# A change to a kernel

A Trainium2 kernel in Tile. Each change is traced through the code before it is run; then its result is given, and at the end why.

## The inputs

From the reference program:

~~~python
D_MODEL = 1024
BATCH = 1
SEQ = 1024
DEPTH = 2
N_MIXERS = 2
N_A = (DEPTH + N_MIXERS - 1) // N_MIXERS
N_B = DEPTH // N_MIXERS
RWKV_HEAD = 64
RWKV_HEADS = D_MODEL // RWKV_HEAD
D_DECAY_LORA = max(32, int(round(1.8 * D_MODEL ** 0.5 / 32)) * 32)
D_AAA_LORA = max(32, int(round(1.8 * D_MODEL ** 0.5 / 32)) * 32)
D_MV_LORA = max(32, int(round(1.3 * D_MODEL ** 0.5 / 32)) * 32)
D_GATE_LORA = max(32, int(round(0.6 * D_MODEL ** 0.8 / 32)) * 32)
GN_EPS = RWKV_HEAD * 1e-5
ATT_HEADS = 16
ATT_HEAD_DIM = D_MODEL // ATT_HEADS
KV_LATENT = 128
IDX_HEADS = 8
IDX_DIM = 64
TOPK_MAX = 256
TOPK_DIV = 4
Q_BLOCK = 128
DSA_PROJ = ATT_HEADS * ATT_HEAD_DIM + KV_LATENT + IDX_HEADS * IDX_DIM + IDX_DIM + IDX_HEADS
REL_BUCKETS = 32
REL_MAX_DIST = 128
FFN_HIDDEN = -(-8 * D_MODEL // (3 * 256)) * 256
DEEPNORM_ALPHA = (2 * DEPTH) ** 0.25
DEEPNORM_BETA = (8 * DEPTH) ** -0.25
LN_EPS = 1e-5
kernel_name = 'hybrid_rwkv7_dsa_deepnorm_adaln'
~~~

The reference program's inputs, by name, type and shape:

~~~text
x: float32 [1, 1024, 1024]
c: float32 [1, 1024]
ada_w: float32 [2, 1024, 6144]
ada_b: float32 [2, 6144]
ln_g: float32 [2, 2, 1024]
ln_b: float32 [2, 2, 1024]
ffn_w_in: float32 [2, 1024, 5632]
ffn_w_out: float32 [2, 2816, 1024]
rwkv_mu: float32 [1, 6, 1024]
rwkv_w_rkv: float32 [1, 3, 1024, 1024]
rwkv_w0: float32 [1, 1024]
rwkv_w1: float32 [1, 1024, 64]
rwkv_w2: float32 [1, 64, 1024]
rwkv_a0: float32 [1, 1024]
rwkv_a1: float32 [1, 1024, 64]
rwkv_a2: float32 [1, 64, 1024]
rwkv_v0: float32 [0, 1024]
rwkv_v1: float32 [0, 1024, 32]
rwkv_v2: float32 [0, 32, 1024]
rwkv_g1: float32 [1, 1024, 160]
rwkv_g2: float32 [1, 160, 1024]
rwkv_k_k: float32 [1, 1024]
rwkv_k_a: float32 [1, 1024]
rwkv_r_k: float32 [1, 16, 64]
rwkv_lnx_g: float32 [1, 1024]
rwkv_lnx_b: float32 [1, 1024]
rwkv_w_out: float32 [1, 1024, 1024]
dsa_w_in: float32 [1, 1024, 1736]
dsa_kv_norm: float32 [1, 128]
dsa_w_uk: float32 [1, 16, 64, 128]
dsa_w_uv: float32 [1, 16, 128, 64]
dsa_w_out: float32 [1, 1024, 1024]
rel_bias: float32 [32, 16]
~~~

## The kernel

This version passes the check below. Parts that the changes do not touch are left out, as marked.

~~~python
import math
from contextlib import ExitStack
import numpy as np
import concourse.bass as bass
import concourse.tile as tile
from concourse import mybir
from concourse._compat import with_exitstack
F32 = mybir.dt.float32
F32R = mybir.dt.float32r
BF16 = mybir.dt.bfloat16
I32 = mybir.dt.int32
I16 = mybir.dt.int16
AF = mybir.ActivationFunctionType
OP = mybir.AluOpType
AX = mybir.AxisListType
PSUM = bass.MemoryType.PSUM
P = 128
T = 1024
D = 1024
KT = D // P
HN = 512
NTT = HN // P
FH = 2816
FT = FH // P
LAG = 2
KAPPA = math.exp(-0.5)
ALPHA = 4.0 ** 0.25
LN_EPS = 1e-5
GN_EPS = 64e-5
RMS_EPS = 1e-6
NEG = -1.0e30
LOWEST = -3.0e38
TOPK = 256
C_ID, C_CEN, C_M, C_M64, C_RST, C_CS, C_CN, C_BLK, C_E4 = 0, 128, 256, 512, 576, 640, 768, 896, 1024
C_ALL = 1025
def constants():
    a = np.zeros((P, C_ALL), np.float32)
    p = np.arange(P)
    a[:, C_ID:C_ID + P] = np.eye(P)
    a[:, C_CEN:C_CEN + P] = np.eye(P) - (p[:, None] // 64 == p[None, :] // 64) / 64.0
    s, t = p % 64, np.arange(64)
    for e in range(2):
        krow = (p // 64) != e
        a[:, C_M + e * 64:C_M + e * 64 + 64] = (s[:, None] < t[None, :]) & krow[:, None]
        a[:, C_M + 128 + e * 64:C_M + 192 + e * 64] = s[:, None] <= t[None, :]
    a[:, C_M64:C_M64 + 64] = s[:, None] > t[None, :]
    a[:, C_RST:C_RST + 64] = (t != 0)[None, :]
    a[:, C_CS:C_CS + P] = np.where(p[None, :] <= p[:, None], 0.0, LOWEST)
    a[:, C_CN:C_CN + P] = np.where(p[None, :] <= p[:, None], 0.0, NEG)
    a[:, C_BLK:C_BLK + P] = p[:, None] // 64 == p[None, :] // 64
    a[0:P:32, C_E4] = 1.0
    oh = np.zeros((32, 384), np.float32)
    for i in range(384):
        n = 255 - i
        if 0 <= n <= 127:
            if n < 16:
                bk = n
            else:
                bk = min(31, 16 + int(np.float32(np.log(np.float32(n / 16.0))) / math.log(8.0) * 16))
            oh[bk, i] += 1.0
            oh[31, i] -= 1.0
    return a, oh
def dap(ap, off, dims):
    return bass.AP(tensor=ap.tensor, offset=ap.offset + off, ap=[list(d) for d in dims])
@with_exitstack
def trunk(ctx, tc, a, out):
    nc = tc.nc
    S = ctx.enter_context
    def pool(st, name, bufs=1, space=None, side=None):
        kw = {} if space is None else {"space": space}
        if side:
            kw["side"] = side
        return st.enter_context(tc.tile_pool(name=name, bufs=bufs, reuse_waits="tile", **kw))
    cp = pool(ctx, "const")
    wp = pool(ctx, "w")
    cur = []
    def banks(st, name, **bufs):
        cur.append((pool(st, name, space=PSUM), bufs))
        st.callback(cur.pop)
    def psx(tag):
        p, bufs = cur[-1]
        return p.tile([P, 512], F32, tag=tag, bufs=bufs[tag], name="ps" + tag)
    psg, pst, psu = (lambda: psx("g")), (lambda: psx("t")), (lambda: psx("u"))
    quad = lambda: [psg(), psg(), psg(), psx("x")]
    mm = nc.tensor.matmul
    V = nc.vector
    A = nc.scalar
    G = nc.gpsimd
    dma = nc.sync.dma_start
    def act(o, i, f=AF.Identity, **kw):
        return A.activation(o, i, f, **kw)
    lastv = [None]
    def sub(eng, lo, x, hi):
        i = eng.tensor_tensor(lo, x, hi.bitcast(F32), op=OP.subtract)
        if eng is V:
            lastv[0] = i
    def hilo(hi, lo, x, eng=G):
        V.tensor_scalar(hi, x, 1.0, None, op0=OP.mult)
        sub(eng, lo, x, hi)
    def gmul(o, x, y):
        G.tensor_tensor(o, x, y, op=OP.mult)
    cst = cp.tile([P, C_ALL], F32, name="cst")
    dma(cst, a["cst"])
    ident = cst[:, C_ID:C_ID + P]
    e4 = cst[:, C_E4:C_E4 + 1]
    NV1, NV2 = 104, 112
    vf = cp.tile([P, NV1 + NV2 + 48], F32, name="vf")
    modf = cp.tile([P, 2, 48], F32, name="modf")
    sa = ExitStack()
    banks(sa, "psA", t=2, u=1, g=2, l=3)
    with ExitStack() as st:
        p0 = pool(st, "p0")
        r1 = p0.tile([P, P], F32, name="r1")
        r2 = p0.tile([P, P], F32, name="r2")
        r3 = p0.tile([P, P], F32, name="r3")
        n = 0
        for nm in ("rwkv_mu", "rwkv_w0", "rwkv_a0", "rwkv_k_k", "rwkv_k_a", "rwkv_r_k", "rwkv_lnx_g", "rwkv_lnx_b"):
            k = 48 if nm == "rwkv_mu" else 8
            if nm in ("rwkv_lnx_g", "rwkv_lnx_b"):
                for b in range(2):
                    dma(r1[n:n + k, 64 * b:64 * b + 64], dap(a[nm], P * b, [[256, 4], [64, 2], [1, 64]]))
            else:
                dma(r1[n:n + k, :], dap(a[nm], 0, [[P, k], [1, P]]))
            n += k
        dma(r2[0:32, :], dap(a["ln_g"], 0, [[P, 32], [1, P]]))
        dma(r2[32:64, :], dap(a["ln_b"], 0, [[P, 32], [1, P]]))
        dma(r2[64:112, :], dap(a["ada_b"], 0, [[P, 48], [1, P]]))
        dma(r3[0:48, :], dap(a["ada_b"], 6 * D, [[P, 48], [1, P]]))
        c8 = p0.tile([8, P], F32, name="c8")
        dma(c8, dap(a["c"], 0, [[P, 8], [1, P]]))
        s8 = p0.tile([8, P], F32, name="s8")
        act(s8, c8, AF.Silu)
        pt = pst()
        nc.tensor.transpose(pt[:, 0:NV1], r1[:NV1, :], ident[:NV1, :NV1])
        nc.tensor.transpose(pt[:, NV1:NV1 + NV2], r2[:NV2, :], ident[:NV2, :NV2])
        nc.tensor.transpose(pt[:, NV1 + NV2:NV1 + NV2 + 48], r3[:48, :], ident[:48, :48])
        nc.tensor.transpose(pt[:, 264:272], s8, ident[:8, :8])
        V.tensor_copy(vf, pt[:, 0:264])
        csr = cp.tile([P, 8, 32], F32, name="csr")
        V.tensor_copy(csr, pt[:, 264:272, None].to_broadcast([P, 8, 32]))
    mu = vf[:, 0:48]
    w0, a0, kkv, kav, rkv, lxg, lxb = (vf[:, 48 + 8 * i:56 + 8 * i] for i in range(7))
    lng = lambda l, s: vf[:, NV1 + (2 * l + s) * 8:NV1 + (2 * l + s) * 8 + 8]
    lnb = lambda l, s: vf[:, NV1 + 32 + (2 * l + s) * 8:NV1 + 40 + (2 * l + s) * 8]
    adb = [vf[:, NV1 + 64:NV1 + 112], vf[:, NV1 + 112:NV1 + 160]]
    ommu = cp.tile([P, 48], F32, name="ommu")
    V.tensor_scalar(ommu, mu, -1.0, 1.0, op0=OP.mult, op1=OP.add)
    omka = cp.tile([P, 8], F32, name="omka")
    V.tensor_scalar(omka, kav, -1.0, 1.0, op0=OP.mult, op1=OP.add)
    ones = cp.tile([P, 1], F32, name="ones")
    V.memset(ones, 1.0)
    mhalf = cp.tile([P, 8], F32, name="mhalf")
    V.memset(mhalf, -0.5)
    gne = cp.tile([P, 1], F32, name="gne")
    V.memset(gne, GN_EPS)
    blk = cst[:, C_BLK:C_BLK + P]
    low = [V, V, G]
    def wst():
        return wp.tile([P, 1024], F32, tag="wst", bufs=3, name="wst")
    def split(st, n=1024, step=512):
        hi, lo = [], []
        for c in range(0, n, step):
            m = min(step, n - c)
            h_ = wp.tile([P, 512], F32R, tag="whi", bufs=6, name="whi")
            l_ = wp.tile([P, 512], F32R, tag="wlo", bufs=6, name="wlo")
            A.copy(h_[:, :m], st[:, c:c + m])
            sub(low[0], l_[:, :m], st[:, c:c + m], h_[:, :m])
            low.append(low.pop(0))
            hi.append(h_)
            lo.append(l_)
        return hi, lo
    def wcols(w, off, ld, ncol=P):
        st = wst()
        dma(st[:, :KT * ncol].rearrange("p (k n) -> p k n", n=ncol), dap(w, off, [[ld, P], [P * ld, KT], [1, ncol]]))
        kp = 512 // ncol
        hi, lo = split(st, KT * ncol, kp * ncol)
        v = lambda t: [t[k // kp][:, k % kp * ncol:k % kp * ncol + ncol] for k in range(KT)]
        return v(hi), v(lo)
    def wrows(w, k0, nk, col, ld, perm=False):
        st = wst()
        st3 = st[:, :nk * 512].rearrange("p (k n) -> p k n", n=512)
        if perm:
            for b in range(2):
                dma(st3[64 * b:64 * b + 64], dap(w, (k0 + b) * P * ld + col, [[ld, 64], [64 * ld, 2], [1, 512]]))
        else:
            dma(st3, dap(w, k0 * P * ld + col, [[ld, P], [P * ld, nk], [1, 512]]))
        hi, lo = split(st, nk * 512)
        return hi, lo
    def mm3(o, lh, ll, rh, rl, first, last):
        mm(o, lh, rh, start=first, stop=False)
        mm(o, lh, rl, start=False, stop=False)
        mm(o, ll, rh, start=False, stop=last)
    bank = ["g"]
    def proj_fm(w, off, ld, xhi, xlo, ncol=P, c=slice(0, 512)):
        wh, wl = wcols(w, off, ld, ncol)
        o = psx(bank[0])
        for k in range(KT):
            mm3(o[:ncol, c], wh[k], wl[k], xhi[k][:, c], xlo[k][:, c], k == 0, k == KT - 1)
        return o
    modd = [tc.dram_tile([48, P], F32, name=f"modd{l}") for l in range(2)]
    def ada(l, j0, j1, stage, tmp):
        for j in range(j0, j1):
            o = psx("l")
            for k2 in range(4):
                st = stage()
                dma(st.rearrange("p (k n) -> p k n", n=512),
                    dap(a["ada_w"], l * D * 6 * D + 2 * k2 * P * 6 * D + j * 512, [[6 * D, P], [P * 6 * D, 2], [1, 512]]))
                for i in range(2):
                    k = 2 * k2 + i
                    q = 32 * (k % 4)
                    mm(o[q:q + 32, :], csr[:, k, :], st[:, i * 512:i * 512 + 512], start=k < 4, stop=k >= 4,
                       skip_group_check=True)
                if k2 < 3:
                    yield
            pm = tmp()
            A.copy(pm, o)
            mp = pst()
            for i in range(4):
                mm(mp[:, i:i + 1], pm[:, i * P:(i + 1) * P], e4, start=i == 0, stop=True, skip_group_check=True)
            V.tensor_tensor(modf[:, l, j * 4:j * 4 + 4], mp[:, 0:4], adb[l][:, j * 4:j * 4 + 4], op=OP.add)
            yield
    def take(gen, n=1000):
        for _ in range(n):
            if next(gen, gen) is gen:
                return
    es = [slice(0, 64), slice(64, 128)]
    def weave(ga, na, gb, nb):
        ia = ib = 0
        while ga or gb:
            if ga and (not gb or ia * nb <= ib * na):
                ia += 1
                ga = None if next(ga, ga) is ga else ga
            else:
                ib += 1
                gb = None if next(gb, gb) is gb else gb
# ... lines 236 to 251 left out
    def ada_done(l, tmp):
        pt = pst()
        nc.tensor.transpose(pt[:48, :P], modf[:, l, :], ident)
        r = tmp()[:48, :P]
        V.tensor_copy(r, pt[:48, :P])
        dma(modd[l], r)
    hsc = cp.tile([P, 4, 8], F32, name="hsc")
    hbi = cp.tile([P, 4, 8], F32, name="hbi")
    def hin_vec(l, s):
        i = 2 * l + s
        sh = modf[:, l, 24 * s:24 * s + 8]
        sc = modf[:, l, 24 * s + 8:24 * s + 16]
        if i == 0:
            V.tensor_scalar(hsc[:, 0, :], sc, 1.0, None, op0=OP.add)
            V.tensor_copy(hbi[:, 0, :], sh)
        else:
            pl, p_s = (i - 1) // 2, (i - 1) % 2
            V.scalar_tensor_tensor(hsc[:, i, :], sc, 1.0, lng(pl, p_s), op0=OP.add, op1=OP.mult)
            V.scalar_tensor_tensor(hbi[:, i, :], sc, 1.0, lnb(pl, p_s), op0=OP.add, op1=OP.mult)
            V.tensor_tensor(hbi[:, i, :], hbi[:, i, :], sh, op=OP.add)
    BW = 384
    bsd = tc.dram_tile([16, P * (BW + 1)], F32, name="bsd")
    def bias_table():
        st = wst()
        rb_, oh_, gr = st[0:32, 0:16], st[0:32, 128:512], st[0:16, 512:896]
        dma(rb_, a["rel_bias"])
        dma(oh_, a["onehot"])
        o = pst()
        mm(o[:16, 0:BW], rb_, oh_, start=True, stop=True)
        V.tensor_copy(gr, o[:16, 0:BW])
        dma(bsd.rearrange("h (q i) -> h q i", i=BW + 1)[:, :, 0:BW], gr[:, None, :].to_broadcast([16, P, BW]))
    with ExitStack() as st:
        ta = pool(st, "ada0")
        take(ada(0, 0, 4, lambda: ta.tile([P, D], F32, tag="ast", bufs=12, name="ast"),
                 lambda: ta.tile([P, 512], F32, tag="pm", bufs=2, name="pm")))
    hin_vec(0, 0)
    zd = [[tc.dram_tile([HN, D], F32, name=f"z{i}_{h}") for h in range(2)] for i in range(3)]
    bkd = [tc.dram_tile([P, KT, 2, HN], F32, name=f"bkd{h}") for h in range(2)]
    vad = [tc.dram_tile([P, 3, KT, HN], F32, name=f"var{h}") for h in range(2)]
    nsd = [tc.dram_tile([KT, P, HN], F32, name=f"nsd{h}") for h in range(2)]
    tsd = [tc.dram_tile([128, 64, 64], F32, name=f"tsd{h}") for h in range(2)]
    t1d = [tc.dram_tile([128, 32, 32], F32, name=f"t1d{h}") for h in range(2)]
    sgd = [tc.dram_tile([160, HN], F32, name=f"sgd{h}") for h in range(2)]
    bod = [tc.dram_tile([P, KT, HN], F32, name=f"bod{h}") for h in range(2)]
    g2d = tc.dram_tile([160, D], F32, name="g2d")
    for e in range(2):
        for b in range(2):
            dma(dap(g2d, e * P + b * 64, [[D, 160], [256, 4], [1, 64]]), dap(a["rwkv_g2"], e * 64 + b * P, [[D, 160], [256, 4], [1, 64]]))
    f1 = cp.tile([P, KT, 16], F32, name="f1")
    f2 = cp.tile([P, KT, 16], F32, name="f2")
    hcar = cp.tile([P, KT], F32, name="hcar")
    def ptile(p1, tag="tmp", bufs=7):
        return p1.tile([P, HN], F32, tag=tag, bufs=bufs, name=tag)
    def mixer(hf, p1, h):
        def mix(m, ft):
            t = ptile(p1)
            act(t, h[ft][:, 1:513], scale=ommu[:, m * 8 + ft:m * 8 + ft + 1])
            V.scalar_tensor_tensor(t, h[ft][:, 0:512], mu[:, m * 8 + ft:m * 8 + ft + 1], t, op0=OP.mult, op1=OP.add)
            return t
        return mix
    def rwkv_head(hf, p1, res):
        h = [p1.tile([P, 513], F32, tag="h", bufs=8, name="h") for _ in range(KT)]
        for ft in range(KT):
            if hf == 0:
                V.memset(h[ft][:, 0:1], 0.0)
            else:
                V.tensor_copy(h[ft][:, 0:1], hcar[:, ft:ft + 1])
        for tt in range(NTT):
            xt = wst()
            dma(xt, a["x"][0, hf * HN + tt * P:hf * HN + tt * P + P, :])
            for q in range(2):
                pt = pst()
                for i in range(4):
                    ft = q * 4 + i
                    nc.tensor.transpose(pt[:, i * P:(i + 1) * P], xt[:, ft * P:(ft + 1) * P], ident)
                for i in range(4):
                    ft = q * 4 + i
                    ho, hi_ = h[ft][:, 1 + tt * P:1 + (tt + 1) * P], pt[:, i * P:(i + 1) * P]
                    if q == 0:
                        act(ho, hi_, scale=hsc[:, 0, ft:ft + 1], bias=hbi[:, 0, ft:ft + 1])
                    else:
                        V.tensor_scalar(ho, hi_, hsc[:, 0, ft:ft + 1], hbi[:, 0, ft:ft + 1], op0=OP.mult, op1=OP.add)
            yield
        if hf == 0:
            for ft in range(KT):
                V.tensor_copy(hcar[:, ft:ft + 1], h[ft][:, 512:513])
        mix = mixer(hf, p1, h)
        lr = lambda: p1.tile([P, 1024], F32, tag="lr", bufs=2, name="lr")
        wa = lr().rearrange("p (k n) -> p k n", n=128)
        dma(wa[:, :, 0:64], dap(a["rwkv_w1"], 0, [[64, P], [64 * P, KT], [1, 64]]))
        dma(wa[:, :, 64:128], dap(a["rwkv_a1"], 0, [[64, P], [64 * P, KT], [1, 64]]))
        ga = lr().rearrange("p (k n) -> p k n", n=128)
        dma(ga, dap(a["rwkv_g1"], 0, [[160, P], [160 * P, KT], [1, 128]]))
        gb_ = p1.tile([P, KT, 32], F32, tag="lr2", name="lr2")
        dma(gb_, dap(a["rwkv_g1"], 128, [[160, P], [160 * P, KT], [1, 32]]))
        pa, pg, pg2 = psx("l"), psx("l"), psx("l")
        for ft in range(KT):
            f, l = ft == 0, ft == KT - 1
            xw, xa, xg = mix(3, ft), mix(4, ft), mix(5, ft)
            mm(pa[0:64, :], wa[:, ft, 0:64], xw, start=f, stop=l, skip_group_check=True)
            mm(pa[64:128, :], wa[:, ft, 64:128], xa, start=f, stop=l, skip_group_check=True)
            mm(pg, ga[:, ft, :], xg, start=f, stop=l)
            mm(pg2[:32, :], gb_[:, ft, :], xg, start=f, stop=l)
            if ft % 2 == 1:
                yield
        tw = ptile(p1, "tw", 1)
        act(tw[0:64, :], pa[0:64, :], AF.Tanh)
        A.copy(tw[64:128, :], pa[64:128, :])
        for src, r0, n in ((pg, 0, 128), (pg2, 128, 32)):
            t = ptile(p1)
            act(t[:n, :], src[:n, :], AF.Sigmoid)
            dma(sgd[hf][r0:r0 + n, :], t[:n, :])
        w2 = lr()
        dma(w2[0:64, :], a["rwkv_w2"][0])
        dma(w2[64:128, :], a["rwkv_a2"][0])
        res += [h, tw, w2]
        yield
    def rwkv_proj(hf, p1, head, between, betweenv):
        tmp = lambda tag="tmp", bufs=7: ptile(p1, tag, bufs)
        h, tw, w2 = head
        mix = mixer(hf, p1, h)
        def mix2(m):
            hi, lo = [], []
            for ft in range(KT):
                t = mix(m, ft)
                hi.append(p1.tile([P, HN], F32R, tag="xs", bufs=20, name="xs"))
                lo.append(p1.tile([P, HN], F32R, tag="xs", bufs=20, name="xs"))
                hilo(hi[ft], lo[ft], t, V if ft % 3 == 2 else G)
            return hi, lo
        dd, av = [], []
        rstb = cst[:, None, C_RST:C_RST + 64].to_broadcast([P, 8, 64])
        rst = tmp("rst", 1)
        V.tensor_copy(rst.rearrange("p (c t) -> p c t", t=64), rstb)
        def low_rank_out():
            for ft in range(KT):
                o = psg()
                mm(o, w2[0:64, ft * P:(ft + 1) * P], tw[0:64, :], start=True, stop=True)
                sg = tmp()
                act(sg, o, AF.Sigmoid, bias=w0[:, ft:ft + 1])
                o = psg()
                mm(o, w2[64:128, ft * P:(ft + 1) * P], tw[64:128, :], start=True, stop=True)
                av.append(p1.tile([P, HN], F32, tag="ak", bufs=16, name="av"))
                act(av[ft], o, AF.Sigmoid, bias=a0[:, ft:ft + 1])
                cs = tmp()
                V.tensor_tensor_scan(cs, rst, sg, 0.0, op0=OP.mult, op1=OP.add)
                c3 = cs.rearrange("p (c t) -> p c t", t=64)
                d = p1.tile([P, 8, 65], F32, tag="d", bufs=8, name="d")
                V.tensor_tensor(d[:, :, 1:65], c3, c3[:, :, 31:32].to_broadcast([P, 8, 64]), op=OP.subtract)
                V.tensor_scalar(d[:, :, 0], c3[:, :, 31], -1.0, None, op0=OP.mult)
                dd.append(d)
        def spill(arr, t):
            if arr in "bk":
                for e in range(2):
                    dma(bkd[hf][64 * e:64 * e + 64, spill.ft, "bk".index(arr) ^ e, :], t[64 * e:64 * e + 64, :])
            else:
                dma(vad[hf][:, "var".index(arr), spill.ft, :], t)
        v3 = lambda t: t.rearrange("p (c t) -> p c t", t=64)
        xh, xl = mix2(1)
        low_rank_out()
        kt, rn = [], []
        def k_rest(ft):
            spill.ft = ft
            kkn = rn[ft]
            act(kkn, kkn, AF.Ln)
            act(kkn, kkn, AF.Exp, scale=-0.5)
            em = p1.tile([P, 8, 65], F32, tag="em", bufs=2, name="em")
            act(em, dd[ft], AF.Exp, scale=KAPPA)
            act(dd[ft], dd[ft], AF.Exp, scale=-KAPPA)
            V.tensor_copy(f1[:, ft, hf * 8:hf * 8 + 8], dd[ft][:, :, 64])
            V.tensor_copy(f2[:, ft, hf * 8:hf * 8 + 8], em[:, :, 0])
            V.scalar_tensor_tensor(kkn, kt[ft], kkv[:, ft:ft + 1], kkn, op0=OP.mult, op1=OP.mult)
            at = tmp("sp", 4)
            V.scalar_tensor_tensor(v3(at), v3(kkn), -1.0, dd[ft][:, :, 0:64], op0=OP.mult, op1=OP.mult)
            spill("a", at)
            V.tensor_tensor(kkn, kkn, av[ft], op=OP.mult)
            bt = tmp("sp", 4)
            V.tensor_tensor(v3(bt), v3(kkn), em[:, :, 1:65], op=OP.mult)
            spill("b", bt)
            G.tensor_scalar(av[ft], av[ft], kav[:, ft:ft + 1], omka[:, ft:ft + 1], op0=OP.mult, op1=OP.add)
            gmul(kt[ft], kt[ft], av[ft])
            k2 = tmp("sp", 4)
            gmul(v3(k2), v3(kt[ft]), em[:, :, 1:65])
            spill("k", k2)
            en = tmp("en", 2)
            for e in range(2):
                r0 = 64 * e
                o = pst()
                for c in range(8):
                    mm(o[r0:r0 + 64, c * 64:c * 64 + 64], at[r0:r0 + 64, c * 64:c * 64 + 64],
                       bt[r0:r0 + 64, c * 64:c * 64 + 64], start=c == 0, stop=True, skip_group_check=True)
                V.tensor_tensor(v3(en)[r0:r0 + 64], v3(o)[r0:r0 + 64],
                                cst[r0:r0 + 64, None, C_M64:C_M64 + 64].to_broadcast([64, 8, 64]), op=OP.mult)
            dma(nsd[hf][ft], en)
        for ft in range(KT):
            o = proj_fm(a["rwkv_w_rkv"], D * D + ft * P, D, xh, xl)
            kt.append(p1.tile([P, HN], F32, tag="ak", bufs=16, name="kt"))
            A.copy(kt[ft], o)
            sq = tmp()
            act(sq, o, AF.Square, scale=kkv[:, ft:ft + 1])
            o = psu()
            mm(o, blk, sq, start=True, stop=True)
            rn.append(tmp())
            V.tensor_scalar(rn[ft], o, 1e-24, None, op0=OP.max)
            between(ft)
            if ft >= LAG:
                k_rest(ft - LAG)
        for ft in range(KT - LAG, KT):
            k_rest(ft)
        xh, xl = mix2(2)
        for ft in range(KT):
            o = proj_fm(a["rwkv_w_rkv"], 2 * D * D + ft * P, D, xh, xl)
            vt = tmp("sp", 4)
            A.copy(vt, o)
            spill.ft = ft
            spill("v", vt)
            betweenv(ft)
        xh, xl = mix2(0)
        for ft in range(KT):
            spill.ft = ft
            vt = tmp()
            dma(vt, vad[hf][:, 0, ft, :])
            o = proj_fm(a["rwkv_w_rkv"], ft * P, D, xh, xl)
            rt = tmp("sp", 4)
            V.tensor_tensor(v3(rt), v3(o), dd[ft][:, :, 1:65], op=OP.mult)
            spill("r", rt)
            rk = tmp()
            V.scalar_tensor_tensor(rk, o, rkv[:, ft:ft + 1], kt[ft], op0=OP.mult, op1=OP.mult)
            o = psu()
            mm(o, blk, rk, start=True, stop=True)
            V.tensor_tensor(vt, vt, o, op=OP.mult)
            for e in range(2):
                dma(bod[hf][64 * (ft % 2):64 * (ft % 2) + 64, ft // 2 * 2 + e, :], vt[64 * e:64 * e + 64, :])
            between(8 + ft)
        between(16)
    def tinv_dve(hf, tp):
        for b in range(2):
            n_ = tp.tile([P, 32, 32], F32, tag="tn", name="tn")
            x_ = tp.tile([P, 32, 32], F32, tag="tx", name="tx")
            for c in range(8):
                dma(n_[16 * c:16 * c + 16], dap(nsd[hf], b * (32 * HN + 32) + c * 64, [[64 * HN, 16], [HN, 32], [1, 32]]))
            V.memset(x_, 0.0)
            V.memset(x_.rearrange("p a b -> p (a b)")[:, 0:1024:33], 1.0)
            for s in range(31):
                m = 31 - s
                t_ = tp.tile([P, 256], F32, tag="tt", bufs=1, name="tt")
                tv = t_[:, :m * (s + 1)].rearrange("p (t j) -> p t j", j=s + 1)
                V.tensor_tensor(tv, n_[:, s + 1:32, s, None].to_broadcast([P, m, s + 1]),
                                x_[:, s, None, 0:s + 1].to_broadcast([P, m, s + 1]), op=OP.mult)
                V.tensor_tensor(x_[:, s + 1:32, 0:s + 1], x_[:, s + 1:32, 0:s + 1], tv, op=OP.add)
                yield
            if b == 0:
                dma(t1d[hf], x_)
            xt = tp.tile([P, 32, 32], F32, tag="tn", name="tn")
            V.tensor_copy(xt, x_.rearrange("p t j -> p j t"))
            dma(dap(tsd[hf], b * (32 * 64 + 32), [[4096, P], [64, 32], [1, 32]]), xt)
            yield
    def tinv_merge(hf, g, tp):
        n1, t1, t2 = (tp.tile([P, 8, 32], F32, tag=f"m{i}", name=f"m{i}") for i in range(3))
        qs = [slice(32 * q, 32 * q + 32) for q in range(4)]
        for q in range(4):
            uq = g * 32 + q * 8
            dma(n1[qs[q]], dap(nsd[hf], (uq % 16 * 64 + 32) * HN + uq // 16 * 64, [[HN, 32], [64 * HN, 8], [1, 32]]))
            dma(t1[qs[q]], dap(t1d[hf], uq * 1024, [[32, 32], [1024, 8], [1, 32]]))
            dma(t2[qs[q]], dap(tsd[hf], uq * 4096 + 32 * 64 + 32, [[64, 32], [4096, 8], [1, 32]]))
        for lh in (n1, t1):
            r_ = tp.tile([P, 8, 32], F32, tag="mr", bufs=2, name="mr")
            for q in range(4):
                o = pst()
                for u in range(8):
                    mm(o[qs[q], u * 32:u * 32 + 32], lh[qs[q], u, :], t2[qs[q], u, :], start=True, stop=True)
                A.copy(r_[qs[q]].rearrange("p a b -> p (a b)"), o[qs[q], :256])
            t2 = r_
        for q in range(4):
            dma(dap(tsd[hf], (g * 32 + q * 8) * 4096 + 32, [[64, 32], [4096, 8], [1, 32]]), r_[qs[q]])
    with ExitStack() as st:
        zp = pool(st, "zp")
        zz = zp.tile([P, 1024], F32, name="zz")
        V.memset(zz, 0.0)
        for hf in range(2):
            dma(dap(tsd[hf], 32 * 64, [[4096, P], [64, 32], [1, 32]]), zz.rearrange("p (a b) -> p a b", b=32))
    with ExitStack() as st:
        tpA = pool(st, "tinvA")
        p1 = pool(st, "proj")
        heads = [[], []]
        hg = [rwkv_head(hf, p1, heads[hf]) for hf in range(2)]
        ti = [tinv_dve(hf, tpA) for hf in range(2)]
        tmp_ = lambda: ptile(p1)
        ad = ada(0, 4, 12, wst, tmp_)
        def betweenv(i):
            take(ti[1], 4)
            if i % 2:
                tinv_merge(0, i // 2, tpA)
        def between0(i):
            if i == 0:
                bias_table()
            if i < 8:
                take(ad, 2)
            if 8 <= i < 16:
                take(hg[1], 1)
        def between1(i):
            if i < 8:
                take(ti[0], 9)
                take(ad, 2)
            elif i == 8:
                take(ad)
                ada_done(0, tmp_)
                hin_vec(0, 1)
            elif i < 16:
                take(ti[1], 9)
            else:
                take(ti[1])
        take(hg[0])
        rwkv_proj(0, p1, heads[0], between0, lambda i: take(ti[0], 0))
        take(hg[1])
        low[:] = [V, G]
        rwkv_proj(1, p1, heads[1], between1, betweenv)
    sa.close()
    low[:] = [V, V, G]
    sb = ExitStack()
    banks(sb, "psB", t=2, u=2, g=2, o=2)
    gbp = pool(ctx, "gb")
    def ln_tiles(l, s, big):
        g = gbp.tile([P, D], F32, tag="G", name="G")
        dma(g, dap(modd[l], (24 * s + 16) * P, [[0, P], [1, D]]))
        if 2 * l + s == 0:
            return g, None, None
        i = 2 * l + s - 1
        lg, lb = big(), big()
        dma(lg, dap(a["ln_g"], i * D, [[0, P], [1, D]]))
        dma(lb, dap(a["ln_b"], i * D, [[0, P], [1, D]]))
        V.tensor_scalar(lg, lg, ALPHA, None, op0=OP.mult)
        V.tensor_scalar(lb, lb, ALPHA, None, op0=OP.mult)
        return g, lg, lb
    def resid(l, s, hf, tt, lnt, r=None):
        held = r is not None
        if not held:
            r = rp[0].tile([P, D], F32, tag="R", bufs=2 if l + s == 0 else 4, name="R")
        i = 2 * l + s
        if i == 0:
            dma(r, a["x"][0, hf * HN + tt * P:hf * HN + tt * P + P, :])
            V.tensor_scalar(r, r, ALPHA, None, op0=OP.mult)
        else:
            if not held:
                dma(r, zd[i - 1][hf][tt * P:tt * P + P, :])
            G.tensor_tensor(r, r, lnt[1], op=OP.mult)
            G.tensor_tensor(r, r, lnt[2], op=OP.add)
        return r
    def evac_y(r, o, n, lnt, tp):
        t = tp()
        V.scalar_tensor_tensor(t, lnt[0][:, n * 512:n * 512 + 512], 1.0, o, op0=OP.add, op1=OP.mult)
        V.tensor_tensor(r[:, n * 512:n * 512 + 512], r[:, n * 512:n * 512 + 512], t, op=OP.add)
    def layernorm(l, s, hf, tt, r, tp):
        st6 = tp.tile([P, 2, 6], F32, tag="st6", bufs=2, name="st6")
        for n in range(2):
            V.bn_stats(st6[:, n, :], r[:, n * 512:n * 512 + 512])
        mv = tp.tile([P, 4], F32, tag="mv", bufs=2, name="mv")
        V.bn_aggr(mv[:, 0:2], st6)
        V.tensor_scalar(mv[:, 1:2], mv[:, 1:2], LN_EPS, None, op0=OP.add)
        G.tensor_tensor(mv[:, 2:3], mv[:, 1:2], mhalf[:, 0:1], op=OP.pow)
        V.scalar_tensor_tensor(mv[:, 3:4], mv[:, 0:1], -1.0, mv[:, 2:3], op0=OP.mult, op1=OP.mult)
        act(r, r, scale=mv[:, 2:3], bias=mv[:, 3:4])
        i = 2 * l + s
        if i == 2:
            pass
        elif i < 3:
            dma(zd[i][hf][tt * P:tt * P + P, :], r)
        else:
            V.tensor_tensor(r, r, fin[0], op=OP.mult)
            V.tensor_tensor(r, r, fin[1], op=OP.add)
            dma(out[0, hf * HN + tt * P:hf * HN + tt * P + P, :], r)
    fin = []
    def out_pair(w, l, s, hf, q, xh, xl, c, lnt, rr, tp, bk, perm=False):
        c = [slice(c + i * P, c + i * P + P) for i in range(2)]
        for n in range(2):
            o = [psx(b) for b in bk[n]]
            for k2 in range(KT // 2):
                wh, wl = wrows(w, 2 * k2, 2, n * 512, D, perm)
                for i in range(2):
                    for j in range(2):
                        k = 2 * k2 + j
                        mm3(o[i], xh[k][:, c[i]], xl[k][:, c[i]], wh[j], wl[j], k == 0, k == KT - 1)
                yield
            for i in range(2):
                evac_y(rr[2 * q + i], o[i], n, lnt, lambda: tp.tile([P, 512], F32, tag="yt", bufs=2, name="yt"))
        for i in range(2):
            layernorm(l, s, hf, 2 * q + i, rr[2 * q + i], tp)
        yield
    def hint():
        return hp.tile([P, HN], F32R, tag="hin", bufs=16, name="hin")
    def big():
        return bp.tile([P, D], F32, tag="z4", bufs=8, name="z4")
    def hin_prep(i, hf, zt=None):
        if zt is None:
            zt = []
            for tt in range(NTT):
                zt.append(big())
                dma(zt[tt], zd[i - 1][hf][tt * P:tt * P + P, :])
        hi, lo = [], []
        for ft in range(KT):
            pt = pst()
            for tt in range(NTT):
                nc.tensor.transpose(pt[:, tt * P:tt * P + P], zt[tt][:, ft * P:ft * P + P], ident)
            t = bp.tile([P, HN], F32, tag="hf32", bufs=2, name="hf32")
            hi.append(hint())
            lo.append(hint())
            act(hi[ft], pt, scale=hsc[:, i, ft:ft + 1], bias=hbi[:, i, ft:ft + 1])
            V.tensor_scalar(t, pt, hsc[:, i, ft:ft + 1], hbi[:, i, ft:ft + 1], op0=OP.mult, op1=OP.add)
            V.tensor_tensor(lo[ft], t, hi[ft].bitcast(F32), op=OP.subtract)
        return hi, lo
    def hin_pair(i, q, zt, hi, lo):
        for f0 in range(0, KT, 2):
            pt = pst()
            for f in range(2):
                for j in range(2):
                    nc.tensor.transpose(pt[:, (2 * f + j) * P:(2 * f + j + 1) * P], zt[2 * q + j][:, (f0 + f) * P:(f0 + f + 1) * P], ident)
            for f in range(2):
                ft, c, o = f0 + f, slice(q * 256, q * 256 + 256), pt[:, f * 256:f * 256 + 256]
                t = bp.tile([P, HN], F32, tag="hf32", bufs=2, name="hf32")[:, 0:256]
                act(hi[ft][:, c], o, scale=hsc[:, i, ft:ft + 1], bias=hbi[:, i, ft:ft + 1])
                V.tensor_scalar(t, o, hsc[:, i, ft:ft + 1], hbi[:, i, ft:ft + 1], op0=OP.mult, op1=OP.add)
                V.tensor_tensor(lo[ft][:, c], t, hi[ft][:, c].bitcast(F32), op=OP.subtract)
    with ExitStack() as st:
        p2 = pool(st, "heads", side="right")
        sc = ExitStack()
        pc = pool(sc, "core")
        rp = [p2]
        yq_tile = lambda: p2.tile([P, KT, 256], F32, tag="yq", bufs=2, name="yq")
        yqs = {0: yq_tile()}
        ct = [(pc.tile([P, KT, 2, 64], F32, name=f"ctbk{i}"), pc.tile([P, KT, 64], F32, name=f"ctv{i}"),
               pc.tile([P, 2, KT, 2, 64], F32, name=f"ctar{i}")) for i in range(2)]
        ttp = [pc.tile([P, KT, 2, 64], F32, name=f"ttp{i}") for i in range(2)]
        uv = [pc.tile([P, 2, KT, 64], F32, name=f"uv{i}") for i in range(2)]
        for i in range(2):
            V.memset(ct[i][2][64:128, :, :, 0, :], 0.0)
            V.memset(ct[i][2][0:64, :, :, 1, :], 0.0)
            G.memset(ttp[i], 0.0)
            G.memset(uv[i], 0.0)
        s_cur = pc.tile([P, KT, 64], F32, tag="S", bufs=2, name="S")
        V.memset(s_cur, 0.0)
        mask2 = cst[:, None, C_M:C_M + 256].to_broadcast([P, 2, 256])
        def load_chunk(hf, c):
            (cbk, cv, car), tt_ = ct[c % 2], ttp[c % 2]
            t = slice(c * 64, c * 64 + 64)
            fl = lambda v: v.rearrange("p a f t -> p (a f) t")
            dma(fl(cbk), fl(bkd[hf][:, :, :, t]))
            dma(cv, vad[hf][:, 0, :, t])
            for e in range(2):
                dma(fl(car[64 * e:64 * e + 64, :, :, e, :]), fl(vad[hf][64 * e:64 * e + 64, 1:3, :, t]))
            for e in range(2):
                last = dma(tt_[64 * e:64 * e + 64, :, e, :], dap(tsd[hf], (c * 16 + e) * 4096, [[64, 64], [2 * 4096, KT], [1, 64]]))
            return last
        def pre_chunk(hf, c):
            (cbk, cv, car), w_ = ct[c % 2], uv[c % 2]
            g1 = []
            for p in range(0, KT, 2):
                o = psg()
                for i in range(2):
                    for e in range(2):
                        mm(o.rearrange("p (i x e t) -> p i x e t", i=2, x=2, e=2)[:, i, :, e, :],
                           cbk[:, p + i].rearrange("p a t -> p (a t)"), car[:, :, p + i, e, :], start=True, stop=True)
                g = pc.tile([P, 2, 256], F32, tag="g1", bufs=8, name="g1")
                V.tensor_tensor(g, o.rearrange("p (a x) -> p a x", x=256), mask2, op=OP.mult)
                g1.append(g)
            bk = []
            for p in range(0, KT, 4):
                o = pst()
                for i in range(4):
                    nc.tensor.transpose(o[:, i * P:i * P + P], cbk[:, p + i].rearrange("p a t -> p (a t)"), ident)
                b = pc.tile([P, 4, 2, 64], F32, tag="bk", bufs=4, name="bk")
                A.copy(b.rearrange("p a e j -> p (a e j)"), o)
                bk.append(b)
            o = pst()
            for p in range(KT):
                for e in range(2):
                    r0 = 64 * (1 - e)
# ... lines 727 to 732 left out
        def chain_chunk(hf, c, g1, bk, yq, state):
# ... lines 734 to 744 left out
            zs = pc.tile([P, KT, 64], F32, tag="zs", bufs=2, name="zs")
# ... lines 746 to 753 left out
            if gc < 15:
# ... lines 755 to 758 left out
                s_new = pc.tile([P, KT, 64], F32, tag="S", bufs=2, name="S")
                fac = pc.tile([P, KT], F32, tag="fac", bufs=2, name="fac")
# ... lines 761 to 773 left out
        def norm(o, y3):
            sq = p2.tile([P, KT, 64], F32, tag="sq", bufs=1, name="sq")
            act(sq.rearrange("p a i -> p (a i)"), o, AF.Square)
            rv = p2.tile([P, KT], F32, tag="rv", bufs=2, name="rv")
# ... lines 778 to 780 left out
            yn = p2.tile([P, KT, 64], F32, tag="yn", bufs=1, name="yn")
# ... lines 782 to 786 left out
        def post_q(hf, q, yq, oh, ol):
            t0 = q * 256
            sg = p2.tile([P, 256], F32, tag="sg", bufs=2, name="sg")
            sg2 = p2.tile([32, 256], F32, tag="sg2", bufs=1, name="sg2")
# ... lines 791 to 796 left out
            for ft in range(KT):
                if ft % 2 == 0:
                    bo = p2.tile([P, 2, 256], F32, tag="bo", bufs=3, name="bo")
# ... lines 800 to 803 left out
                r2 = p2.tile([P, 256], F32, tag="r2", bufs=2, name="r2")
                V.scalar_tensor_tensor(r2, yq[:, ft, :], lxg[:, ft:ft + 1], bo[:, ft % 2, :], op0=OP.mult, op1=OP.add)
                V.scalar_tensor_tensor(r2, r2, lxb[:, ft:ft + 1], o, op0=OP.add, op1=OP.mult)
                oh.append(p2.tile([P, 256], F32R, tag="oq", bufs=16, name="oq"))
                ol.append(p2.tile([P, 256], F32R, tag="oq", bufs=16, name="oq"))
# ... lines 809 to 812 left out
        def tail(hf, q, yq):
            oh, ol = [], []
            yield from post_q(hf, q, yq, oh, ol)
            if q == 0:
                lnt[hf] = ln_tiles(0, 0, None)
            rr = {2 * q + i: resid(0, 0, hf, 2 * q + i, lnt[hf]) for i in range(2)}
            yield from out_pair(a["rwkv_w_out"], 0, 0, hf, q, oh, ol, 0, lnt[hf], rr, p2, ("oo", "oo"), True)
# ... lines 820 to 822 left out
        def back(n=1, keep=0):
            with tc.issue_after(gate[0].ins):
                for _ in range(n):
                    while len(bg) > keep and next(bg[0], bg) is bg:
                        bg.pop(0)
# ... lines 828 to 831 left out
        for gc in range(17):
# ... lines 833 to 841 left out
            if gc == 16:
# ... lines 843 to 846 left out
                zt = [rz.tile([P, D], F32, tag="R", bufs=4, name="R") for _ in range(NTT)]
# ... lines 848 to 868 left out
    FG = ((0, 8), (8, 15), (15, 22))
    NPAIR = 5
    def ffn(l, hfs, zt, step=lambda gate: None, x=None, pairs=False):
        with ExitStack() as st:
            tp = pool(st, f"ffn{l}{hfs[0]}")
            yt = lambda: tp.tile([P, 512], F32, tag="yt", bufs=2, name="yt")
            win, wo = a["ffn_w_in"], a["ffn_w_out"]
            bi, bo_ = l * D * 2 * FH, l * FH * D
            def gate_up(j, c, h_, l_):
                og = proj_fm(win, bi + j * P, 2 * FH, *x, c=c)
                sl = tp.tile([P, HN], F32, tag="sl", bufs=2, name="sl")
                act(sl[:, c], og[:, c], AF.Silu)
                ou = proj_fm(win, bi + FH + j * P, 2 * FH, *x, c=c)
                V.tensor_tensor(sl[:, c], sl[:, c], ou[:, c], op=OP.mult)
                hilo(h_[:, c], l_[:, c], sl[:, c], V)
            for hf in hfs:
                for g, (j0, j1) in enumerate(FG):
                    hh, hl = [], []
                    hid = lambda: tp.tile([P, HN], F32R, tag="hid", bufs=16, name="hid")
# ... lines 888 to 940 left out
    LDW = 1736
# ... lines 942 to 945 left out
    with kw:
        ak = pool(kw, "attkeep")
        ckvh = ak.tile([P, 8, P], F32R, name="ckvh")
        ckvl = ak.tile([P, 8, P], F32R, name="ckvl")
        ckh = ak.tile([P, T], F32R, name="ckh")
        ckl = ak.tile([P, T], F32R, name="ckl")
        msk = {}
        for b in range(2, 8):
            msk[b] = ak.tile([P, (b + 1) * P], F32, name=f"sc{b}")
        msk[0] = cst[:, C_CN:C_CN + P]
        msk[1] = ak.tile([P, 256], F32, name="mk1")
        V.memset(msk[1][:, 0:128], 0.0)
        V.tensor_copy(msk[1][:, 128:256], cst[:, C_CN:C_CN + P])
        EV = (9, 3)
        def dsa_proj(hf, tp, kih, kil, kvn, step):
            xh, xl = hin_prep(2, hf)
            dt = lambda: tp.tile([P, HN], F32, tag="dt", bufs=3, name="dt")
# ... lines 963 to 969 left out
            wt = tp.tile([P, HN], F32, tag="wt", name="wt")
# ... lines 971 to 974 left out
            wix = tp.tile([P, 32], F32, tag="wix", bufs=2, name="wix")
            V.tensor_copy(wix, pt[:, 0:32])
            qi = []
            for i in range(4):
                o = proj_fm(win, 1152 + i * P, LDW, xh, xl)
                h_ = tp.tile([P, HN], F32R, tag="qi", bufs=8, name="qi")
                l_ = tp.tile([P, HN], F32R, tag="qi", bufs=8, name="qi")
# ... lines 982 to 984 left out
            def latent():
# ... lines 986 to 991 left out
                st_ = tp.tile([P, 12], F32, tag="rms", bufs=2, name="rms")
                jk = tp.tile([P, P], F32, tag="jk", bufs=2, name="jk")
# ... lines 994 to 1009 left out
            def query(ft):
                o = proj_fm(win, ft * P, LDW, xh, xl)
                t = dt()
                A.copy(t, o)
                dma(qd[hf][ft], t)
                step(t)
# ... lines 1016 to 1018 left out
            for b in range(hf * 4, hf * 4 + 4):
# ... lines 1020 to 1024 left out
                for h in range(8):
# ... lines 1026 to 1030 left out
                    for s0, s1 in zip(cut, cut[1:]):
                        o = psg()
                        mm3(o[:, :s1 - s0], qh, ql, kih[r0:r0 + 64, s0:s1], kil[r0:r0 + 64, s0:s1], True, True)
                        rl = tp.tile([P, 512], F32, tag="rl", bufs=3, name="rl")
# ... lines 1035 to 1047 left out
        def topk(hf):
            bl = [b for b in range(hf * 4, hf * 4 + 4) if b >= 2]
            n = len(bl)
            key, fl, cd, gi = (ak.tile([P, n], I32, tag=f"{nm}{hf}", name=nm) for nm in ("key", "fl", "cd", "gi"))
            ct_ = ak.tile([P, n], F32, tag=f"ct{hf}", name="ct_")
# ... lines 1053 to 1069 left out
            def count(src):
                for i, b in enumerate(bl):
                    w = (b + 1) * P
                    V.tensor_scalar(jb[:, :w], src[i], cf[:, i:i + 1], 0.0, op0=OP.is_ge, op1=OP.add, accum_out=ct_[:, i:i + 1])
# ... lines 1074 to 1107 left out
        def hook(gen, per=1, first=True):
            if first:
                next(gen)
            def step(gate):
                with tc.issue_after(lastv[0].ins):
                    take(gen, per)
            return step
        def attention(hf):
            with ExitStack() as st:
# ... lines 1117 to 1119 left out
                def load_q(p):
                    q = tp.tile([P, HN], F32, tag="at", bufs=1, name="at")
                    dma(q, qd[hf][p])
                    qh = tp.tile([P, HN], F32R, tag="qh", bufs=2, name="qh")
                    ql = tp.tile([P, HN], F32R, tag="ql", bufs=2, name="ql")
                    hilo(qh, ql, q)
                    return qh, ql
                def finish(p, rb, oT):
                    rbf = rb.rearrange("p a b -> p (a b)")
                    V.tensor_tensor(rbf, rbf, oT, op=OP.mult)
                    oh.append(hint())
                    ol.append(hint())
                    hilo(oh[p], ol[p], rbf)
                q_, end = load_q(0), None
                for p in range(KT):
                    qh, ql = q_
                    uk = tp.tile([P, P], F32, tag="uk", bufs=1, name="uk")
                    dma(uk, dap(a["dsa_w_uk"], p * P * P, [[P, P], [1, P]]))
                    ukh = tp.tile([P, P], F32R, tag="ukh", bufs=2, name="ukh")
                    ukl = tp.tile([P, P], F32R, tag="ukl", bufs=2, name="ukl")
                    A.copy(ukh, uk)
                    V.tensor_tensor(ukl, uk, ukh.bitcast(F32), op=OP.subtract)
                    uvw = tp.tile([P, 2, 64], F32, tag="uvw", bufs=2, name="uvw")
                    dma(uvw, dap(a["dsa_w_uv"], 2 * p * P * 64, [[64, P], [P * 64, 2], [1, 64]]))
                    bias = tp.tile([P, 2, 256], F32, tag="bias", bufs=2, name="bias")
                    dma(bias, dap(bsd, 2 * p * P * (BW + 1) + 127, [[BW, P], [P * (BW + 1), 2], [1, 256]]))
                    sm = tp.tile([P, 16], F32, tag="sm", bufs=2, name="sm")
                    for e in range(2):
# ... lines 1148 to 1152 left out
                        lh = tp.tile([P, HN], F32R, tag="lh", bufs=2, name="lh")
                        ll = tp.tile([P, HN], F32R, tag="ll", bufs=2, name="ll")
# ... lines 1155 to 1157 left out
                        for bi in range(4):
# ... lines 1159 to 1162 left out
                            mb = tp.tile([P, 256], F32, tag="mb", bufs=3, name="mb")
                            G.tensor_tensor(mb[:, 256 - w:], msk[b][:, n - w:n], bias[:, e, 256 - w:], op=OP.add)
                            lg = big()
                            mx = tp.tile([P, 4], F32, tag="mx", bufs=8, name="mx")
# ... lines 1167 to 1184 left out
                        for s in range(nb[3]):
# ... lines 1186 to 1189 left out
                            ph = tp.tile([P, 512], F32R, tag="ph", bufs=2, name="ph")
                            pl = tp.tile([P, 512], F32R, tag="pl", bufs=2, name="pl")
# ... lines 1192 to 1203 left out
                        ols = tp.tile([P, HN], F32, tag="ols", bufs=1, name="ols")
# ... lines 1205 to 1209 left out
                    rc = tp.tile([8, P], F32, tag="rc", bufs=1, name="rc")
                    V.tensor_copy(rc, pt[:8, :P])
                    dma(rcd[hf][p], rc)
                    rb = tp.tile([P, 4, P], F32, tag="rb", name="rb")
# ... lines 1214 to 1217 left out
            with ExitStack() as st:
# ... lines 1219 to 1221 left out
                for q in range(2):
                    take(out_pair(a["dsa_w_out"], 1, 0, hf, q, oh, ol, q * 256, lnt, rr, tp, ("gg", "gx")))
                return rr, (oh, ol)
        with ExitStack() as st:
            tp = pool(st, "dsaproj")
            kvn = tp.tile([P, P], F32, name="kvn")
            dma(kvn, dap(a["dsa_kv_norm"], 0, [[0, P], [1, P]]))
            kih = tp.tile([P, T], F32R, name="kih")
            kil = tp.tile([P, T], F32R, name="kil")
# ... lines 1231 to 1246 left out
_INS = ['x', 'c', 'ada_w', 'ada_b', 'ln_g', 'ln_b', 'ffn_w_in', 'ffn_w_out', 'rwkv_mu', 'rwkv_w_rkv', 'rwkv_w0', 'rwkv_w1',
        'rwkv_w2', 'rwkv_a0', 'rwkv_a1', 'rwkv_a2', 'rwkv_g1', 'rwkv_g2', 'rwkv_k_k', 'rwkv_k_a', 'rwkv_r_k', 'rwkv_lnx_g',
        'rwkv_lnx_b', 'rwkv_w_out', 'dsa_w_in', 'dsa_kv_norm', 'dsa_w_uk', 'dsa_w_uv', 'dsa_w_out', 'rel_bias']
def kernel(**inputs):
# ... lines 1251 to 1259 left out
    for name, v in arrays.items():
        named[f"in_{name}_dram"] = v
        args[name] = nc.dram_tensor(f"in_{name}_dram", v.shape, mybir.dt.from_np(v.dtype), kind="ExternalInput").ap()
    out = nc.dram_tensor("out_0_dram", (1, T, D), F32, kind="ExternalOutput").ap()
# ... lines 1264 to 1268 left out
~~~

## The check

Each version is built for the chip and then run in the instruction-level simulator with its race detector on. The run must end, and the outputs must be finite and agree with the reference within bounds. A version can fail by a data race, a semaphore race, a deadlock, NaN or inf, wrong values, a read of memory that it has not written, or a refusal by the build. The simulator fills memory that was never written with NaN and refuses most reads of bytes that still belong to an earlier tile. Tile gives a tile its slot at its first write; tiles of one tag take their slots in the order in which the code first writes them, while other ready work may be reordered; a deadlock over slots is found when the kernel is built. The race detector takes semaphore waits and drains, with what follows from them, as order. Queue order serves between TensorE's matmuls and transposes, except in the row-tile case below; on another engine it does not order a compute instruction's write after an earlier compute instruction's read, whatever the distance. It also counts as data races, when nothing orders them, two engines on one PSUM bank and 32-partition quadrant, reads included; two matmuls from different row tiles of one tiling mode into one bank and quadrant; and two Pool instructions in which different Q7 cores both read or both write the same 16 partitions, the cores being counted from each operand's start partition. A wait on an engine's compute instruction covers its earlier compute instructions. Most reads of SBUF or PSUM bytes last written under another tensor's name are refused, padding included.

## Change 1, to the kernel above

~~~diff
--- before.py
+++ after.py
@@ -22,7 +22,7 @@
 NTT = HN // P
 FH = 2816
 FT = FH // P
-LAG = 2
+LAG = 4
 KAPPA = math.exp(-0.5)
 ALPHA = 4.0 ** 0.25
 LN_EPS = 1e-5
@@ -455,11 +455,11 @@
             between(ft)
             if ft >= LAG:
                 k_rest(ft - LAG)
-        for ft in range(KT - LAG, KT):
-            k_rest(ft)
         xh, xl = mix2(2)
         for ft in range(KT):
             o = proj_fm(a["rwkv_w_rkv"], 2 * D * D + ft * P, D, xh, xl)
+            if ft < LAG:
+                k_rest(KT - LAG + ft)
             vt = tmp("sp", 4)
             A.copy(vt, o)
             spill.ft = ft
@@ -538,7 +538,8 @@
         tmp_ = lambda: ptile(p1)
         ad = ada(0, 4, 12, wst, tmp_)
         def betweenv(i):
-            take(ti[1], 4)
+            if i >= LAG:
+                take(ti[1], 6)
             if i % 2:
                 tinv_merge(0, i // 2, tpA)
         def between0(i):
~~~

### Trace

1. Hunks in order.
   - Hunk 1: `LAG = 4`. `k_rest(ft - LAG)` trails the k projection by four; each `rn[ft]` (tag `tmp`, 7 slots of [128,512] F32) lives longer.
   - Hunk 2: the trailing `k_rest` loop goes; `k_rest(KT - LAG + ft)` sits in the v loop after `proj_fm` and before `vt`. Touched: tags `sp` (4), `em` (2), `en` (2), PSUM `t` (2) beside an open `g` bank, `spill.ft`, DRAM `nsd`, `bkd`, `vad`.
   - Hunk 3: `betweenv` takes 6 steps of `ti[1]` from i = 4 on, instead of 4 at every i; reads of `nsd[1]` move.

2. Coverage of `k_rest`. The k loop runs `if ft >= LAG`: ft 4 gives 0, ft 7 gives 3. The v loop gives 4, 5, 6, 7 at ft 0 to 3. Each index runs once, and `rn`, `kt` hold eight entries by then. Complete.

3. Does tag `tmp` run out of slots? At ft = 0: `sq`, `rn[0]`. At ft = 3, `rn[0..3]` are held and `between(3)` may add ada's `pm`: five. At ft = 4, `sq` makes five with four rn, `rn[4]` makes six, and `sq` is free after `mm(o, blk, sq, ...)`. Any `pm` then makes six. `k_rest(0)` takes no `tmp` and ends its use of `rn[0]` at `V.tensor_tensor(v3(bt), v3(kkn), em[:, :, 1:65], ...)`. ft = 5 and 7 repeat a peak of six. A strict slot rotation would matter: counting from `rn[0]`, `sq` of ft = 4 is the seventh tile after it, even without a `pm`. The slot is given at first write out of the pool's free slots, so `rn[0]` need not be the slot taken. Six of seven fits.

4. `mix2(2)` with `rn[4..7]` held. Three slots remain. Each `t` is freed by its `hilo`, which writes two `xs` tiles. `xs` has 20 slots and 16 belong to `mix2(1)`; the fifth new tile needs an old one released, which the ft = 7 projection does. That projection precedes in code and in PSUM needs only `g` banks, emptied by `A.copy(kt[ft], o)` and the Square. No cycle arises, because nothing here waits on `k_rest(4)`.

5. v loop, ft = 0. `o` holds one of two `g` banks. `k_rest(4)` takes `at`, `bt`, `k2` from `sp`, then `vt` is the fourth; all are freed by their spills and the `nsd` matmuls. Its PSUM comes from `pst()`, two tiles, one per `e`, each emptied into `en`. It asks for no `g`, so `A.copy(vt, o)` is reachable. Since tags are first written in code order and each count fits in code order, the earliest unfinished instruction can always obtain its slot.

6. Is `spill.ft` stale for `v`? `k_rest(4)` sets 4, but `spill.ft = ft` stands after it and before `spill("v", vt)`. Closed by that line.

7. Operands still intact? `k_rest` overwrites `dd[ft]` with the exponential and multiplies `kt[ft]`; the readers are the r loop's `dd[ft][:, :, 1:65]` and `kt[ft]`, after ft = 3 of the v loop. `f1`, `f2` are written there too, before the core. `mix2(2)` reads only `h`, `mu`, `ommu`.

8. `nsd[1]` against `tinv_dve`. Its load `[[64 * HN, 16], ...]` spans all 16 heads, thus every ft. `k_rest(7)` issues `dma(nsd[hf][ft], en)` at ft = 3; `ti[1]` starts in `betweenv(4)`. Writer comes first in code, so Tile's dependency gives the wait. Under the old condition i = 0 would have read unwritten heads; `if i >= LAG` prevents it. For hf = 0, `take(ti[0], 0)` takes nothing.

9. Steps left. `ti[1]` has 2 × 32 = 64 yields. Now 4 × 6 = 24, then 7 × 9 = 63 in `between1`, then `take(ti[1])`. It finishes. `ti[0]` got 72 steps in the k loop, so `tinv_merge(0, 0)` at i = 1 finds `tsd[0]` and `t1d[0]` complete, and single-slot `tn`, `tx` are free for `ti[1]`.

10. Engine neighbours. The moved matmuls at r0 = 0 and 64 write separate `t` tiles, in different quadrants, apart from the open `g` bank. The PSUM page makes same bank and quadrant the hazard; two `pst()` tiles that are live together do not share a bank. Pool operands in `k_rest` cover partitions 0 to 127 on both sides, so each Q7 core keeps its own 16.

11. Forecast: a pass. The riskiest new access is `ti[1]`'s load of `nsd[1]`, closed by `if i >= LAG:`. The residual doubt is `tmp` pressure, six of seven slots at the peak.

Verdict before the run: it passes the check (chance of passing: 86 in 100).

### Result

The version passed the check.

## Why change 1 passed

A near version produced NaN or inf:

~~~text
NonfiniteError: nsd1_235 has 6144 nan elements, 37.5%
~~~

From that version to this one:

~~~diff
--- before.py
+++ after.py
@@ -539,5 +539,6 @@
         ad = ada(0, 4, 12, wst, tmp_)
         def betweenv(i):
-            take(ti[1], 4)
+            if i >= LAG:
+                take(ti[1], 6)
             if i % 2:
                 tinv_merge(0, i // 2, tpA)
~~~

With `LAG = 4`, `k_rest(4)` to `k_rest(7)` run inside the v loop at ft = 0 to 3, so `dma(nsd[hf][ft], en)` for the last four slabs moves to that loop. The first step of `tinv_dve` reads `nsd[1]` across all 16 heads with `[[64 * HN, 16], [HN, 32], [1, 32]]`, and each ft slab holds two heads. `if i >= LAG:` holds `ti[1]` back until `betweenv(4)`, after `k_rest(7)` at ft = 3. Tile then has every writer earlier in the code and makes the load wait for it.

The near version called `take(ti[1], 4)` already at i = 0. There `k_rest(0)` to `k_rest(4)` had been issued: five slabs, ten heads. Six heads were unwritten. One load takes 16 × 32 × 32 = 16384 elements, and 6 × 1024 = 6144 of them is 37.5%, the message's count for `nsd1_235`. Likely it is the load at c = 0, since the message names the tensor and not the DMA. Tile orders a read after writes already traced; a write that comes later in the code cannot feed it. That follows from the code and the message. In the kernel before the change, the loop `for ft in range(KT - LAG, KT)` finished `nsd` before the v loop, which protected the early `take`.

Raising 4 to 6 only changes pacing: 24 steps, then 63, cover the 64 yields.

The trace in hindsight. Step 8 decided it: it named the 16-head load, the last writer at ft = 3 and the guard, and said that i = 0 "would have read unwritten heads". The near run confirms this to the count. The recount agrees: 64 yields in `tinv_dve`, 24 and 63 steps taken, 72 for `ti[0]`, and a `tmp` peak of six in seven slots. The doubt left open in steps 3 and 11, pressure on `tmp` with a strict rotation in mind, is settled for the build and the simulator: no deadlock over slots was found. Steps 4 and 5, on `xs`, `sp` and the two `g` banks, are borne out in the same way. That `f1` and `f2` are read only in the core rests on left-out lines in part. Nothing here was run on a chip.

To carry over. When a producer loop is deferred into a later loop, find each consumer started inside that later loop and check that its first read, over its whole access pattern, comes in code order after the last deferred write. Compare the slabs written at that trip with the slabs the pattern names.
